# A change to a kernel

A Trainium2 kernel in raw Bass. Each change is traced through the code before it is run; then its result is given, and at the end why.

## The inputs

From the reference program:

~~~python
D_MODEL = 1024
BATCH = 1
SEQ = 1024
DEPTH = 1
CHUNK = 64
Q_BLOCK = 128
HEAD_DIM = 64
N_HEADS_FOX = 8
N_HEADS_DSA = 8
IDX_HEADS = 8
IDX_DIM = 64
TOPK_MAX = 256
ROPE_THETA = 10000.0
N_GROUPS = 4
EXPERTS_PER_GROUP = 8
N_EXPERTS = N_GROUPS * EXPERTS_PER_GROUP
TOP_K_INNER = 2
D_EXPERT = 512
EPS = 1e-6
W_FOX = N_HEADS_FOX * HEAD_DIM
W_DSA = N_HEADS_DSA * HEAD_DIM
IN_SPLITS = (W_FOX, W_FOX, W_FOX, N_HEADS_FOX,
             W_DSA, HEAD_DIM, HEAD_DIM,
             IDX_HEADS * IDX_DIM, IDX_DIM, IDX_HEADS,
             D_MODEL, D_MODEL)
IN_COLS = 3 * W_FOX + N_HEADS_FOX + W_DSA + 2 * HEAD_DIM + IDX_HEADS * IDX_DIM + IDX_DIM + IDX_HEADS + 2 * D_MODEL
POOL_WINDOWS = (2, 4, 8, 16)
POOL_GROUPS = len(POOL_WINDOWS)
POOL_WIDTH = D_MODEL // 2
POOL_GROUP_DIM = POOL_WIDTH // POOL_GROUPS
RNN_WIDTH = D_MODEL
RNN_HEADS = 16
RNN_HEAD_DIM = RNN_WIDTH // RNN_HEADS
RNN_CONV = 4
LRU_C = 8.0
D_FF = 3 * D_MODEL
FFN_CONV = 3
PLE_DIM = 256
N_BRANCH = 2
def setup_inputs(seed=0):
    out = dict(first_inputs(seed))
    for name, value in second_inputs(seed + 1).items():
        if name != "x":
            out[name + "_2"] = value
    return out
def setup_inputs(seed=0):
    import zlib
    import numpy as np
    out = dict(_drawn_inputs(seed))
    spreads = {}
    factors = {'norm1_g': 4.293,
     'b_gate': 8.0,
     'qn_fox': 8.0,
     'kn_fox': 8.0,
     'qn_dsa': 8.0,
     'kn_dsa': 8.0,
     'router_b_grp': 33.189,
     'router_b_exp': 30.842,
     'b_rg_gates_2': 21.748,
     'ffn_conv_b_2': 5.176,
     'g_ple_gate_2': 8.0,
     'g_ple_post_2': 3.818,
     'norm2_g': 3.838,
     'g_mix_pre_2': 2.877,
     'g_mix_post_2': 3.319,
     'pool_scale_2': 3.786,
     'g_ffn_post_2': 3.512}
    for name, (base, spread) in spreads.items():
        noise = np.random.default_rng([zlib.crc32(name.encode()), seed]).standard_normal(out[name].shape)
        drawn = base * np.exp(spread * noise) if base else spread * noise
        out[name] = __import__('jax').numpy.asarray(drawn.astype(out[name].dtype))
    for name, factor in factors.items():
        out[name] = (out[name] * factor).astype(out[name].dtype)
    return out
~~~

## The kernel

This version passes the check below. Parts that the changes do not touch are left out, as marked.

~~~python
from contextlib import ExitStack
import numpy as np
import concourse.bass as bass
from concourse import mybir
F32 = mybir.dt.float32
F32R = mybir.dt.float32r
BF16 = mybir.dt.bfloat16
I32 = mybir.dt.int32
ACT = mybir.ActivationFunctionType
ALU = mybir.AluOpType
AX = mybir.AxisListType
ds = bass.ds
P = 128
D = 1024
T = 1024
KD = D // P
NB = T // P
HALF = 512
HD = 64
NH = 8
TOPK = 256
EPS = 1e-6
SCALE = HD ** -0.5
# ... lines 24 to 54 left out
VECTORS = [
    [("ada_b", 48), ("norm1_g", 8), ("norm2_g", 8), ("b_gate", 16), ("g_mix_pre_2", 8),
# ... lines 57 to 62 left out
VROWS = [sum(n for _, n in t) for t in VECTORS]
# ... lines 64 to 71 left out
ITEMS = [("iq", 4), ("keys", 1), ("dviwfl", 1), ("gates", 16), ("fv", 4), ("qkd", 12), ("proj", 16), ("wout", 8),
         ("pool", 4), ("rx", 8), ("g2", 16), ("rg", 8), ("mix", 16), ("wo", 8),
         ("ffn0", 24), ("ffn1", 24), ("ffn2", 24), ("plep", 2), ("pleg", 8)]
N0 = {}
_at = 0
for _name, _n in ITEMS:
    N0[_name] = _at
    _at += _n
# ... lines 80 to 85 stand in the diff
    return ap.rearrange(f"{' '.join(names)} -> ({' '.join(names)})")
def program(nc, A, out):
    alloc = nc.alloc_sbuf_tensor_at
    sems, suffix = {}, ""
    def S(name):
        if name not in sems:
            sems[name] = nc.alloc_semaphore(name=name + suffix)
        return sems[name]
# ... lines 94 to 102 left out
    o_b = place(98304)
    o_bh, o_bl, o_c = o_b, o_b + 32768, o_b + 65536
# ... lines 105 to 108 left out
    Ah = alloc("Ah", [P, KD, T], F32R, offset=o_ah)
    Al = alloc("Al", [P, KD, T], F32R, offset=o_al)
# ... lines 111 to 113 left out
    TT = alloc("TT", [P, 4, T], F32, offset=o_t)
    def small(name, shape, dt=F32):
        n = int(np.prod(shape[1:])) * (2 if dt == BF16 else 4)
        return alloc(name, shape, dt, offset=place((n + 31) // 32 * 32))
    ident = small("ident", [P, P])
# ... lines 119 to 125 left out
    MOD = small("MOD", [P, 48])
# ... lines 127 to 129 left out
    eps = small("eps", [P, 1])
    bs = small("bs", [P, 10, 8])
    att = small("att", [P, 4, 4])
    gq = small("gq", [P, 13])
    one = small("one", [P, 1])
    small_end = at
    def vec(name, j=0, n=1):
        return VEC[:, VCOL[name] + j:VCOL[name] + j + n]
# ... lines 138 to 150 left out
    trig = alloc("trig", [P, 4, T], F32, offset=o_b + 71936)
    QKD = alloc("QKD", [P, 12, T], F32, offset=o_b)
    IQ = alloc("IQ", [P, 4, T], F32, offset=o_b + 32768)
    KX = alloc("KX", [P, T], F32, offset=o_b + 49152)
    V = alloc("V", [P, NB, 512], F32, offset=o_b + 53248)
    DV = alloc("DV", [P, NB, HD], F32, offset=o_b + 69632)
    SCW = [(b + 1) * P for b in range(NB)]
    SCO = [sum(SCW[:b]) for b in range(NB)]
    SC = alloc("SC", [P, sum(SCW)], F32, offset=o_b + 71680)
    SQ = alloc("SQ", [P, 2, T], F32, offset=o_b + 90112)
    E = alloc("E", [P, 8, T], F32, offset=o_b)
    nF = alloc("nF", [NH, T], F32, offset=o_b + 8192)
    FZ = alloc("FZ", [P, 6, NB, NH], F32, offset=o_b + 16384)
    incl = alloc("incl", [P, P], F32, offset=o_b + 16384 + 2048)
    junk = alloc("junk", [P, T], BF16, offset=o_b + 28672)
    junk_act = alloc("junk_act", [P, T], BF16, offset=o_b + 30720)
# ... lines 167 to 172 stand in the diff
    o_rw = o_t + 12288
    rw = alloc("rw", [P, KD, 36], F32, offset=o_rw)
# ... lines 175 to 178 left out
    SHROW = alloc("SHROW", [P, D], F32, offset=o_b + 45056)
    R = lambda name, shape, off, dt=F32: alloc(name, shape, dt, offset=o_b + 49152 + off)
# ... lines 181 to 251 left out
    acc = [nc.alloc_psum_tensor(f"acc{i}", [P, T], F32) for i in range(2)]
    XX = nc.alloc_psum_tensor("XX", [P, T], F32)
    X = [XX[:, i * HALF:(i + 1) * HALF] for i in range(2)]
    Y = nc.alloc_psum_tensor("Y", [P, T], F32)
# ... lines 256 to 273 left out
    WOUT = A["w_out"][0].rearrange("(k p) n -> p k n", p=P)
# ... lines 275 to 307 left out
    def load(sp, n, r, src, k=KD, m=P, first=False, part=0):
        if not first:
            sp.wait_ge(w_lo, n - 1)
        sp.dma_start(wraw[:, r, 0:k, part:part + m], src).then_inc(w_land[r], 16)
    def load_run(sp, n0, n, src_of, k=KD):
# ... lines 313 to 315 left out
    def split(pool, n, r, land, k=KD, m=P, first=False, hi=whi, lo=wlo):
        ch = chain(pool, "pool")
# ... lines 318 to 322 left out
        pool.tensor_tensor(lo[:, r, 0:k, 0:m], wraw[:, r, 0:k, 0:m], hi[:, r, 0:k, 0:m].bitcast(F32),
                           ALU.subtract).then_inc(w_lo, 1)
    def split_run(pool, n0, n, k=KD):
        ch = chain(pool, "pool")
# ... lines 327 to 352 left out
    def ada_rows(dve, ch, total, rows, k, to=None, first=0):
# ... lines 354 to 358 left out
    def ada_columns(pe, total, cols, n):
# ... lines 360 to 362 left out
        last.then_inc(S("ada_cols"), 1)
    @block.gpsimd
    def _(pool):
        ch = chain(pool, "pool")
# ... lines 367 to 374 left out
        ch(pool.affine_select(out=causb[:], in_=causb[:], compare_op=ALU.is_ge, fill=NEG, base=0,
                              pattern=[[-1, P]], channel_multiplier=1))
        ch(pool.affine_select(out=strict[:], in_=strict[:], compare_op=ALU.is_gt, fill=0.0, base=0,
                              pattern=[[1, P]], channel_multiplier=-1))
        pool.sem_inc(S("setup"), 1)
    @block.sync
    def _(sp):
# ... lines 382 to 389 left out
        for t, tile in enumerate(VECTORS):
            for name, n in tile:
# ... lines 392 to 397 left out
                else:
                    src = flat(A[name])
                    sp.dma_start(vlate[r0:r0 + n, t, :], src.rearrange("(j p) -> j p", p=P)).then_inc(S("vec_in"), 16)
# ... lines 401 to 405 left out
    def _(pe):
        pe.wait_ge(S("setup"), 1)
        pe.wait_ge(S("c_in"), 48)
        pe.transpose(Y[:, HALF:HALF + EARLY_VEC], early[0:EARLY_VEC, :], ident[0:EARLY_VEC, 0:EARLY_VEC])
        pe.transpose(Y[:, 0:KD], crow[0:KD, :], ident[0:KD, 0:KD]).then_inc(S("setup"), 1)
        for b in range(NB):
            pe.wait_ge(S(f"block_in{b}"), 16)
        for m in range(KD):
# ... lines 414 to 416 left out
            for b in range(NB):
                last = pe.transpose(acc[m % 2][:, b * P:(b + 1) * P], xrows[:, b, m * P:(m + 1) * P], ident[:])
# ... lines 419 to 421 left out
        for b in range(NB):
            last = pe.matmul(Y[:, b * P:(b + 1) * P], rootb[:, b, :], ident[:], start=True, stop=True)
        last.then_inc(S("n1_spread"), 1)
        for r in range(2):
            pe.wait_ge(acc_free[r], KD // 2)
        pe.wait_ge(S("ada_sum"), 1)
# ... lines 428 to 445 stand in the diff
        act.dma_start(crow[0:KD, :], flat(A["c"]).rearrange("(j p) -> j p", p=P)).then_inc(S("c_in"), 16)
        for name, n in VECTORS[0][:2]:
# ... lines 448 to 450 left out
        ch(act.activation(cact[:, 0, :], Y[:, 0:KD], ACT.Sigmoid))
        act.sem_inc(S("setup"), 1)
        act.preload_act_table_set("natural_log_exp_and_others")
        for b in range(NB):
            act.wait_ge(S(f"block_in{b}"), 16)
            ch(act.activation(xsq[:], xrows[:, b, :], ACT.Square, accum_out=bs[:, 0, b:b + 1]))
        ch(act.activation(bs[:, 1, :], bs[:, 0, :], ACT.Ln, scale=1.0 / D, bias=eps[:]))
        ch(act.activation(bs[:, 1, :], bs[:, 1, :], ACT.Exp, scale=-0.5))
        act.sem_inc(S("n1_root"), 1)
        for m in range(KD):
            act.wait_ge(S("xT_ps"), m + 1)
            ch(act.activation(C[:, m, :], acc[m % 2][:], ACT.Copy))
# ... lines 463 to 465 left out
    def _(dve):
        ch = chain(dve, "dve")
        dve.wait_ge(S("setup"), 3)
        ch(dve.tensor_tensor(cact[:, 1, :], cact[:, 0, :], Y[:, 0:KD], ALU.mult))
        ch(dve.tensor_copy(VEC[:, 0:EARLY_VEC], Y[:, HALF:HALF + EARLY_VEC]))
        ch(dve.tensor_scalar(bs[:, 4, :], vec("ada_b", 8, 8), 1.0, None, ALU.add))
        dve.sem_inc(S("setup"), 1)
        def rows(q, k):
            dve.wait_ge(S(f"ada_land{k}" if q else f"m_land{k}"), 16)
            end = k == SUMMED[q][-1]
            ada_rows(dve, ch, XX[:], adaraw[q][:, k, :], k, TT[:, 2 + q, :] if end else None, SUMMED[q][0])
# ... lines 477 to 492 left out
        dve.wait_ge(S("ada_cols"), 1)
# ... lines 494 to 498 left out
    def mean_square(tag, src, tmp, wait, summed=0):
# ... lines 500 to 531 left out
        ch = chain(act, "act")
        act.wait_ge(S(mean_done[0]), mean_done[1])
        ch(act.activation(r, Y[:], ACT.Ln, bias=eps[:]))
        ch(act.activation(r, r, ACT.Exp, scale=-0.5))
        act.sem_inc(S(tag + "_root"), 1)
    def newton_step(dve, ch, tag, r, t, to=None):
# ... lines 538 to 556 left out
    def mean_half(pe, h, squares, first, last, done):
        pe.matmul(Y[:, tokens(h)], meanD[:], squares[:, tokens(h)], start=first, stop=last).then_inc(done, 1)
    def root_half(act, tag, r, h, mean, done="_mean"):
        ch = chain(act, "act")
# ... lines 561 to 570 left out
    def high_half(act, tag, m, h, gain):
        act.activation(Ah[:, m, tokens(h)], C[:, m, tokens(h)], ACT.Copy, scale=gain(m)).then_inc(S(tag + "_hi"), 1)
    def low_half(dve, tag, m, h, gain):
        dve.wait_ge(S(tag + "_hi"), KD * h + m + 1)
        dve.scalar_tensor_tensor(Al[:, m, tokens(h)], C[:, m, tokens(h)], gain(m), Ah[:, m, tokens(h)].bitcast(F32),
                                 ALU.mult, ALU.subtract).then_inc(S(tag + "_lo"), 1)
    def split_rows(tag, m, act=None, dve=None, gain=None):
        if act is not None:
            act.activation(Ah[:, m, :], C[:, m, :], ACT.Copy, scale=gain(m)).then_inc(S(tag + "_hi"), 1)
# ... lines 580 to 583 left out
    def normed(tag, src, rstd, gain, shift, dh, dl, wait, keep=False):
        @block.vector
        def _(dve):
            ch = chain(dve, "dve")
            def scale(m):
                ch(dve.scalar_tensor_tensor(src[:, m, :], src[:, m, :], gain(m), rstd, ALU.mult, ALU.mult))
                dve.sem_inc(S(tag + "_scaled"), 1)
            def low(m):
                dve.wait_ge(S(tag + "_hi"), m + 1)
                if shift is None or keep:
                    low_part = dve.tensor_tensor(dl[:, m, :], src[:, m, :], dh[:, m, :].bitcast(F32), ALU.subtract)
                else:
                    low_part = dve.scalar_tensor_tensor(dl[:, m, :], src[:, m, :], shift(m), dh[:, m, :].bitcast(F32),
                                                        ALU.add, ALU.subtract)
                low_part.then_inc(S(tag + "_lo"), 1)
            wait(dve)
            scale(0)
            scale(1)
            for m in range(KD):
                if m + 2 < KD:
                    scale(m + 2)
                low(m)
        @block.scalar
        def _(act):
            for m in range(KD):
                act.wait_ge(S(tag + "_scaled"), m + 1)
                if keep:
                    chain(act, "act")(act.activation(src[:, m, :], src[:, m, :], ACT.Identity, bias=shift(m)))
                if shift is None or keep:
                    high_part = act.activation(dh[:, m, :], src[:, m, :], ACT.Copy)
                else:
                    high_part = act.activation(dh[:, m, :], src[:, m, :], ACT.Identity, bias=shift(m))
                high_part.then_inc(S(tag + "_hi"), 1)
    @block.vector
    def _(dve):
        ch = chain(dve, "dve")
        def scale(m):
            dve.scalar_tensor_tensor(scaled[:, m, :], C[:, m, :], gm[:, 0, m:m + 1], Y[:], ALU.mult, ALU.mult)\
# ... lines 622 to 635 stand in the diff
            dve.scalar_tensor_tensor(Al[:, m, :], scaled[:, m, :], MOD[:, m:m + 1], Ah[:, m, :].bitcast(F32),
                                     ALU.add, ALU.subtract).then_inc(S("n1_lo"), 1)
    @block.scalar
# ... lines 639 to 645 stand in the diff
        ch(dve.tensor_tensor(tmp, x, TT[:, 0, :], ALU.mult))
        ch(dve.tensor_tensor(swapped, swapped, TT[:, 1, :], ALU.mult))
        ch(dve.tensor_tensor(x, tmp, swapped, ALU.add))
    def swap_halves(act, dst, src, done):
        for q in range(4):
            act.dma_start(dst[32 * q:32 * q + 32, :], src[32 * (q ^ 1):32 * (q ^ 1) + 32, :]).then_inc(done, 16)
# ... lines 652 to 655 left out
    row = lambda t, j: t[:, ds(j, 1), :].rearrange("p a n -> p (a n)")
    half = lambda h: slice(HD * (h % 2), HD * (h % 2) + HD)
# ... lines 658 to 663 stand in the diff
    for _g, (_j, _b, _c, _w) in enumerate(dot_pairs):
        for _e in range(2):
# ... lines 666 to 672 left out
    def _(sp):
        for n in (2, 3):
            load(sp, n, n % 2, W1[:, :, C_IQ + n * P:C_IQ + (n + 1) * P])
        load(sp, 4, 0, W1[:, :, C_IK:C_IK + HD], m=HD)
        load(sp, 4, 0, W1[:, :, C_DK:C_DK + HD], m=HD, part=HD, first=True)
        load(sp, 5, 1, W1[:, :, C_DV:C_DV + HD], m=HD)
        load(sp, 5, 1, W1[:, :, C_IW:C_IW + 8], m=8, part=HD, first=True)
        load(sp, 5, 1, W1[:, :, C_FL:C_FL + 8], m=8, part=HD + 8, first=True)
# ... lines 681 to 683 left out
        for j in range(16):
            load(sp, G0 + j, j % 2, W1[:, :, C_G + j * P:C_G + (j + 1) * P])
            if j == 3:
                sp.wait_ge(S("k_norm"), 4)
                swap_halves(sp, E[:, 7, :], KX[:], S("k_swapped"))
            if j >= 4:
                gate_out(j - 4)
        for j in range(4):
            load(sp, V0 + j, j % 2, W1[:, :, C_FV + j * P:C_FV + (j + 1) * P])
# ... lines 693 to 709 left out
    def _(pe):
# ... lines 711 to 714 left out
        def mean_of(src, bank, done):
            for h in range(2):
                last = pe.matmul(bank[:, h * HALF:(h + 1) * HALF], meanH[:], src[:, h * HALF:(h + 1) * HALF],
                                 start=True, stop=True)
            last.then_inc(S(done), 1)
# ... lines 720 to 731 left out
        def between(n, k):
# ... lines 733 to 742 left out
            if n == G0 + 5 and k == 3:
                pe.wait_ge(S("lf_done"), 1)
                pe.wait_ge(S("dots_free0"), len(dot_pairs))
                for b in range(NB):
                    o = Y[0:NH, b * P:(b + 1) * P]
# ... lines 748 to 751 left out
            if V0 < n <= V0 + 4 and k == 2:
# ... lines 753 to 758 left out
                rows_of(E[:, 4 + j % 2, :], P, "v_turned")
            if Q0 < n and k == 3:
                q_mean(n - Q0 - 1)
        def q_mean(j):
            pe.wait_ge(S("q_sq"), j + 1)
            if j == 0:
                pe.wait_ge(S("v_rows"), 5)
# ... lines 766 to 773 stand in the diff
        for j in range(KD):
            pe.wait_ge(S("n1_lo"), j + 1)
            for r in range(2):
                for h in range(2):
                    o, cols = acc[r][:, tokens(h)], tokens(h)
                    pe.matmul(o, whi0[:, r, j, :], Ah[:, j, cols], start=(j == 0), stop=False)
                    pe.matmul(o, whi0[:, r, j, :], Al[:, j, cols], start=False, stop=False)
                    last = pe.matmul(o, wlo0[:, r, j, :], Ah[:, j, cols], start=False, stop=(j == KD - 1))
                if j == KD - 1:
                    last.then_inc(w_used, 1)
            if j == 3:
                pe.wait_ge(S("vec_in"), 16 * N_VEC)
                for t, n in enumerate(VROWS):
                    skip = 0 if t else EARLY_VEC
                    last = pe.transpose(XX[:, t * P + skip:t * P + n], vlate[0:n - skip, t, :], ident[0:n - skip, 0:n - skip])
                last.then_inc(S("setup"), 1)
        for n in range(2, Q0 + 12):
            product(pe, n, n % 2, Ah, Al, free=take(n % 2),
                    m=HD + 16 if n == 5 else P, after=lambda k, n=n: between(n, k))
            if n == 5:
                pe.wait_ge(S("k_norm"), 1)
                mean_of(SQ[:, 0, :], XX, "k_norm")
        q_mean(11)
    @block.scalar
    def _(act):
        ch = chain(act, "act")
        def out_of(n, *parts):
            act.wait_ge(w_used, n + 1)
            for dst, src, func, kw in parts:
                ch(act.activation(dst, src, func, **kw))
# ... lines 804 to 844 left out
        def relus(first, last):
            for g in range(first, last):
                j, b, c, w = dot_pairs[g]
                act.wait_ge(S("dots"), g + 1)
                for e in range(2):
# ... lines 850 to 852 left out
                    ch(act.activation(E[:, u % 4, c:c + w], two_banks[g % 2][:, e * HALF:e * HALF + w], ACT.Relu))
                    act.sem_inc(S(f"dots_free{g % 2}"), 1)
                    act.sem_inc(S("relu"), 1)
        def gate(j):
            act.wait_ge(w_used, G0 + j + 1)
            if j >= 2:
                act.wait_ge(S(f"gates1_st{j % 2}"), 16 * (j // 2))
            ch(act.activation(TT[:, 2 + j % 2, :], acc[j % 2][:], ACT.Sigmoid, bias=vec("b_gate", j)))
            act.sem_inc(acc_free[j % 2], 1)
            act.sem_inc(S("gate_done"), 1)
        def count_above(i):
            act.wait_ge(S("mid"), i + 1)
            for b in BY_ACT:
                ch(act.activation(junk_act[:, 0:SCW[b]], SCb[b], ACT.Sign, bias=bs[:, 2, b - 2:b - 1],
                                  scale=-1.0, accum_out=bs[:, 3, b - 2:b - 1]))
            act.sem_inc(S("signs"), 1)
        def v_rows(j):
            act.wait_ge(S("v_turned"), j + 2)
            ch(act.activation(V[:, :, j * P:(j + 1) * P], rows, ACT.Copy))
            act.sem_inc(S("v_rows"), 1)
        for j in range(3):
# ... lines 874 to 886 stand in the diff
                    count_above(26 + 2 * j + i)
                if j and i == 0:
                    v_rows(j - 1)
            out_of(V0 + j, copy(E[:, 4 + j % 2, :], acc[j % 2][:]))
# ... lines 891 to 895 left out
        def q_out(j):
            if j >= 2:
                act.wait_ge(S("q_normed"), j - 1)
            if Q_TILES[j] == 6:
                act.wait_ge(S("searched"), 2)
            if Q_TILES[j] == 0:
                act.wait_ge(S("nF_st"), 16)
            out_of(Q0 + j, copy(QKD[:, Q_TILES[j], :], acc[j % 2][:]), (SQ[:, j % 2, :], acc[j % 2][:], ACT.Square, {}))
            act.sem_inc(S("q_sq"), 1)
# ... lines 905 to 911 stand in the diff
            act.wait_ge(S("q_normed"), j + 1)
            if j:
                act.wait_ge(S("q_roped"), j)
            swap_halves(act, E[:, 6, :], QKD[:, 8 + j, :], S("q_swapped"))
        for j in range(12):
            q_out(j)
            if j == 1:
                q_root(j)
            if 1 <= j <= 4:
                q_swap(j - 1)
            if j != 1:
                q_root(j)
    @block.vector
    def _(dve):
        ch = chain(dve, "dve")
# ... lines 927 to 929 left out
        for t, n in enumerate(VROWS):
            skip = 0 if t else EARLY_VEC
            ch(dve.tensor_copy(VEC[:, t * P + skip:t * P + n], XX[:, t * P + skip:t * P + n]))
        a, n, u = trig[:, 0, :], trig[:, 1, :], trig[:, 2, :]
        ch(dve.tensor_copy(u, posi[:]))
        ch(dve.tensor_scalar(a, u, vec("freq"), None, ALU.mult))
        ch(dve.tensor_scalar(n, a, 1.0 / TWO_PI, ROUND, ALU.mult, ALU.add))
        ch(dve.tensor_scalar(n, n, ROUND, None, ALU.subtract))
# ... lines 938 to 946 left out
        for j in range(13):
            src = "qn_fox" if j < 4 else "kn_fox" if j < 8 else "qn_dsa" if j < 12 else "kn_dsa"
# ... lines 949 to 953 left out
        z, e, l, t, fz, before = (FZ[:, k, :, :] for k in (0, 1, 2, 3, 4, 5))
# ... lines 955 to 1023 left out
        def ranked(b, above, tied, rank):
            w, c = SCW[b], slice(b - 2, b - 1)
            above, tied, rank = above[:, 0:w], tied[:, 0:w], rank[:, 0:w]
            ch(dve.tensor_scalar(above, SCb[b], high[:, c], None, ALU.is_gt, ALU.add, accum_out=cnt[:, c]))
            ch(dve.tensor_scalar(need[:, c], cnt[:, c], -1.0, float(TOPK), ALU.mult, ALU.add))
            ch(dve.scalar_tensor_tensor(tied, SCb[b], low[:, c], above, ALU.is_ge, ALU.subtract))
            ch(dve.tensor_tensor_scan(rank, tied, above, 0.0, ALU.add, ALU.bypass))
        def masked(b, above, tied, rank):
            w, c = SCW[b], slice(b - 2, b - 1)
            above, tied, rank = above[:, 0:w], tied[:, 0:w], rank[:, 0:w]
            ch(dve.scalar_tensor_tensor(tied, rank, need[:, c], tied, ALU.is_le, ALU.mult))
            ch(dve.tensor_tensor(above, above, tied, ALU.add))
            ch(dve.tensor_scalar(SCb[b], above, 1.0, -NEG, ALU.subtract, ALU.mult))
        def q_norm(j):
            tile = Q_TILES[j]
            dve.wait_ge(S("q_root"), j + 1)
            normalise(QKD[:, tile, :], gq[:, tile:tile + 1], TT[:, 2 + j % 2, :], SQ[:, j % 2, :], two_banks[j % 2][:])
            dve.sem_inc(S("q_normed"), 1)
        def q_rope(j):
            dve.wait_ge(S("q_swapped"), 64 * j + 64)
            rotate(dve, ch, QKD[:, 8 + j, :], E[:, 6, :], E[:, 7, :])
            dve.sem_inc(S("q_roped"), 1)
# ... lines 1046 to 1069 stand in the diff
        sp.wait_ge(w_used, N0["qkd"] + 12)
        def forget_sums(j):
            if j >= 2:
                sp.wait_ge(S("s_max"), 2 * NB * (j - 1))
# ... lines 1074 to 1079 stand in the diff
            if n in (2, 10):
                forget_sums(2 + n // KD)
            if n >= 2:
                sp.wait_ge(S("ada_used"), len(SUMMED[0]) + len(SUMMED[1]) + n - 1)
            ada_load(sp, TT[:, n % 2, :], 2 + n // KD, n % KD, S("ada2_land%d" % (n % 2)))
    @block.tensor
# ... lines 1086 to 1091 stand in the diff
            for c in range(0, SCW[b], HALF):
                w = min(HALF, SCW[b] - c)
# ... lines 1094 to 1103 left out
        def turn(u):
            for s in (2 * u, 2 * u + 1):
                pe.wait_ge(S("p_ready"), s + 1)
                for i, (c, n) in enumerate(groups[s]):
                    g = g0[s] + i
# ... lines 1109 to 1120 stand in the diff
            if b == 0 and 0 <= q < 4:
                pe.wait_ge(S("o_out"), 2 * pair)
                ada_columns(pe, TT[:, 2 + q % 2, :], Y[:, HALF:HALF + KD], q + 3)
            if b == 4 and 0 <= q < 4:
                pe.wait_ge(S("mod_out"), q + 1)
            pe.wait_ge(S("pt_ready"), g0[2 * u + 2])
            for k in range(b + 1):
                for e in range(2):
                    h = 2 * j + e
                    v = V[:, k, h * HD:(h + 1) * HD] if kind == "fox" else DV[:, k, :]
# ... lines 1131 to 1137 stand in the diff
            if u + 2 < len(units):
                scores(u + 2)
# ... lines 1140 to 1144 left out
    def _(dve):
        ch = chain(dve, "dve")
        def biased(s):
            kind, j, b = units[s // 2]
# ... lines 1149 to 1159 stand in the diff
        def scaled(s):
# ... lines 1161 to 1167 stand in the diff
                dve.wait_ge(S("ada2_land%d" % (n % 2)), 16 * (n // 2 + 1))
                ada_rows(dve, ch, TT[:, 2 + q % 2, :], TT[:, n % 2, :], k)
                if k == KD - 1:
# ... lines 1171 to 1182 stand in the diff
            if u + 1 < len(units):
                biased(2 * u + 2)
# ... lines 1185 to 1200 stand in the diff
                g = g0[s] + i
                act.wait_ge(S("p_turned"), g + 1)
                act.activation(PT[s % 4][:, c:c + n, :], X[g % 2][:, 0:n * P].rearrange("p (a b) -> p a b", b=P),
                               ACT.Copy).then_inc(S("pt_ready"), 1)
        def out_of_bank(u):
            kind, j, b = units[u]
            act.wait_ge(S("pv"), u + 1)
# ... lines 1208 to 1214 stand in the diff
            if u + 1 < len(units):
                exps(2 * u + 2)
                exps(2 * u + 3)
            turned(2 * u)
# ... lines 1219 to 1237 stand in the diff
            n = 2 * m + N0["proj"]
            load(sp, n, 0, WPF[:, :, ds(m * P, P)], k=4)
            load(sp, n + 1, 1, WPD[:, :, ds(m * P, P)], k=4)
        def gate_pair(m, r):
            for g in range(2):
# ... lines 1243 to 1249 stand in the diff
            for r in range(2):
# ... lines 1251 to 1256 stand in the diff
            if m:
# ... lines 1258 to 1264 stand in the diff
                sp.dma_start(rw[:, :, N_GRP:], A["router_w_exp"][0].rearrange("(k p) n -> p k n", p=P)).then_inc(S("rt_in"), 16)
                sp.dma_start(rbias[:, 0:N_GRP], A["router_b_grp"].broadcast_to([P, N_GRP])).then_inc(S("rt_in"), 16)
# ... lines 1267 to 1269 left out
        for m in range(KD - 3, KD):
            x1_out(m)
            if m == KD - 2:
                sp.wait_ge(w_used, N0["wout"] + 8)
# ... lines 1274 to 1277 left out
    def _(pool):
        split_run(pool, N0["proj"], 16, k=4)
        split_run(pool, N0["wout"], 8)
    LOGITS = N_GRP + N_EXP
    shift2 = lambda j: MOD[:, 24 + j:25 + j]
    gain2 = lambda m: gm[:, 1, m:m + 1]
    def route(pe, j):
        pe.wait_ge(S("n2_lo"), j + 1)
        for h in range(2):
            o, cols = Y[0:LOGITS, h * HALF:(h + 1) * HALF], slice(h * HALF, (h + 1) * HALF)
            pe.matmul(o, rwh[:, j, :], Ah[:, j, cols], start=(j == 0), stop=False)
            pe.matmul(o, rwh[:, j, :], Al[:, j, cols], start=False, stop=False)
            last = pe.matmul(o, rwl[:, j, :], Ah[:, j, cols], start=False, stop=(j == KD - 1))
# ... lines 1291 to 1319 left out
    def _(dve):
        ch = chain(dve, "dve")
# ... lines 1322 to 1345 left out
        for m in range(KD):
            dve.wait_ge(w_used, N0["wout"] + m + 1)
# ... lines 1348 to 1362 left out
    def _(act):
        ch = chain(act, "act")
        with act.Fori(0, 4) as i:
            for r in range(2):
                m = 2 * i + r
                act.wait_ge(S("merge_sum"), m + 1)
                act.activation(row(Bh, m), TT[:, 2 * r, :], ACT.Copy).then_inc(S("merge_hi"), 1)
        def gained(m):
            act.wait_ge(S("n2_lo"), m + 1)
            act.wait_ge(S("x1T_st"), 16 * (m + 1))
            act.activation(C[:, m, :], C[:, m, :], ACT.Copy, scale=gain2(m)).then_inc(S("n2_gained"), 1)
        act.preload_act_table_set(LN_EXP)
        for m in range(KD):
            if m:
                gained(m - 1)
            if m == KD - 1:
                act.wait_ge(S("shift_row_ps"), 1)
                act.wait_ge(w_used, N0["wout"] + 8)
                act.activation(SHROW[:], XX[:], ACT.Copy).then_inc(S("shift_row"), 1)
# ... lines 1382 to 1436 left out
        ch = chain(act, "act")
# ... lines 1438 to 1442 left out
        ch(act.activation(root2, root2, ACT.Exp, scale=-0.5))
# ... lines 1444 to 1465 left out
        ch = chain(pool, "pool")
# ... lines 1467 to 1473 left out
        ch = chain(dve, "dve")
# ... lines 1475 to 1524 left out
        upto, taken_by, after, before = (rNt[:, k, :] for k in range(4))
# ... lines 1526 to 1588 left out
    def _(sp):
# ... lines 1590 to 1616 left out
        end = last_slot(sp)
# ... lines 1618 to 1624 left out
        sp.wait_ge(S("up_lo"), end * UPS + UPS)
# ... lines 1626 to 1629 left out
    def _(pool):
# ... lines 1631 to 1655 left out
        end = last_slot(pool)
# ... lines 1657 to 1711 left out
    def _(act):
# ... lines 1713 to 1717 left out
        def rows_hi(s):
            act.wait_ge(S("x_turned"), s + 1)
            turned_rows(lambda k, src: act.activation(XTh[:, k, :], src, ACT.Copy).then_inc(S("x_hi"), 1))
        def high_up(s, q, first=False):
# ... lines 1722 to 1724 left out
            act.activation(mhi[:, q, :], mraw[:, q, :], ACT.Copy).then_inc(S("up_hi"), 1)
        def high_down(s, j):
            act.wait_ge(S(f"m_land{UPS + j}"), s * 16 + 16)
            act.wait_ge(S("down_used"), s * 4 + j + 1)
            act.activation(mhi[:, UPS + j, :], mraw[:, UPS + j, :], ACT.Copy).then_inc(S("down_hi"), 1)
        def result(s):
            act.wait_ge(S("down_used"), s * 4 + 8)
            act.wait_ge(S("ys_free"), s + 1)
            act.activation(YO[:], acc[1][:], ACT.Copy).then_inc(S("y_out"), 1)
        def slot(s, first=False, last=False):
# ... lines 1735 to 1745 left out
            act.activation(HTh[:], Y[:, 0:HALF].rearrange("p (m n) -> p m n", m=4), ACT.Copy).then_inc(S("h_hi"), 1)
# ... lines 1747 to 1750 left out
        end = last_slot(act)
# ... lines 1752 to 1754 left out
        slot(end, last=True)
        for j in range(2):
            act.wait_ge(w_land[j], landed[N0["pool"] + j])
            act.activation(whi[:, j, :, :], wraw[:, j, :, :], ACT.Copy).then_inc(S("pool_hi"), 1)
        result(end)
        act.wait_ge(w_land[0], landed[N0["pool"] + 2])
        act.activation(whi2[:, 0, :, :], wraw[:, 0, :, :], ACT.Copy).then_inc(S("pool_hi"), 1)
# ... lines 1762 to 1764 left out
    def _(dve):
# ... lines 1766 to 1790 left out
        def slot(s, first=False, last=False):
# ... lines 1792 to 1805 left out
            dve.tensor_tensor(HTl[:], Y[:, 0:HALF].rearrange("p (m n) -> p m n", m=4), HTh[:].bitcast(F32),
                              ALU.subtract).then_inc(S("h_lo"), 1)
        end = last_slot(dve)
# ... lines 1809 to 1811 left out
        slot(end, last=True)
        def low_pool(j, hi, lo):
            dve.wait_ge(S("pool_hi"), j + 1)
            dve.tensor_tensor(lo, wraw[:, j % 2, :, :], hi.bitcast(F32), ALU.subtract).then_inc(w_lo, 1)
# ... lines 1816 to 1822 left out
        ch = chain(dve, "dve")
# ... lines 1824 to 1835 left out
    def scale_rows(act, b):
        act.wait_ge(S(f"block_in{b}"), 32)
        act.activation(G12[:, 0, b, :], G12[:, 0, b, :], ACT.Copy, scale=WTOK[:, 0, b:b + 1]).then_inc(S("y_scaled"), 1)
# ... lines 1839 to 1873 left out
        ch = chain(pool, "pool")
# ... lines 1875 to 1921 left out
        ch = chain(act, "act")
# ... lines 1923 to 1942 left out
        ch = chain(dve, "dve")
# ... lines 1944 to 2003 left out
    def _(act):
        ch = chain(act, "act")
# ... lines 2006 to 2038 left out
            act.sem_inc(S("mult"), 1)
# ... lines 2040 to 2047 left out
        for j in range(KD):
            if j < 4:
                act.wait_ge(S("pooled"), j + 1)
                act.activation(Bl2[:, j, :], UP[:, j, :], ACT.Copy).then_inc(S("d_hi"), 1)
# ... lines 2052 to 2055 left out
            act.activation(Bh[:, j, :], C[:, j, :], ACT.Copy).then_inc(S("lru_hi"), 1)
    @block.vector
    def _(dve):
        ch = chain(dve, "dve")
# ... lines 2060 to 2067 left out
        def pooled_unit(i):
# ... lines 2069 to 2071 left out
            step = i - (0, 3, 7, 12)[g]
# ... lines 2073 to 2203 left out
        ch = chain(pool, "pool")
# ... lines 2205 to 2245 left out
        product_half(pe, 0, 1, Ah, Al, w_used, after=mean4)
# ... lines 2247 to 2250 left out
        ch = chain(dve, "dve")
# ... lines 2252 to 2267 left out
    def _(act):
        ch = chain(act, "act")
        with act.Fori(0, 4) as i:
            for r in range(2):
                m = 2 * i + r
                act.wait_ge(S("merge_sum"), m + 1)
                act.activation(row(Ah, m), TT[:, 2 * r, :], ACT.Copy).then_inc(S("merge_hi"), 1)
# ... lines 2275 to 2278 left out
        ch = chain(act, "act")
# ... lines 2280 to 2331 left out
        ch = chain(dve, "dve")
# ... lines 2333 to 2384 left out
    for c in range(CH):
        n0 = N0[f"ffn{c}"]
        @block.sync
        def _(sp):
# ... lines 2389 to 2393 left out
            else:
# ... lines 2395 to 2401 left out
                for t in range(2):
                    sp.wait_ge(w_lo, N0["plep"] + t - 1)
                    sp.dma_start(wraw[:, t, :, :].rearrange("p (k m) n -> p k (m n)", k=2),
                                 WPP[:, :, t * HALF:(t + 1) * HALF]).then_inc(w_land[t], 16)
# ... lines 2406 to 2414 left out
        def _(pe):
# ... lines 2416 to 2420 left out
            if c == CH - 1:
                pe.wait_ge(S("p_in"), 16)
                for k in range(2):
                    for b in range(NB):
                        last = pe.transpose(p_banks[k][:, b * P:(b + 1) * P], PR[:, b, k * P:(k + 1) * P], ident[:])
                    last.then_inc(S("p_turned"), 1)
# ... lines 2427 to 2489 left out
        def _(act):
            ch = chain(act, "act")
            with act.Fori(0, 4) as i:
                ch.enter(i, 2)
                for r in range(2):
# ... lines 2495 to 2499 left out
                    act.activation(row(Bh, j), TT[:, 2 * r, :], ACT.Copy).then_inc(S("hid_hi"), 1)
# ... lines 2501 to 2555 left out
    def _(act):
        ch = chain(act, "act")
        for k in range(2):
            act.wait_ge(S("p_turned"), k + 1)
            act.activation(pTh[:, k, :], p_banks[k][:], ACT.Copy).then_inc(S("p_hi"), 1)
# ... lines 2561 to 2606 left out
        ch = chain(dve, "dve")
# ... lines 2608 to 2702 left out
~~~

## The check

Each version is built for the chip and then run in the instruction-level simulator with its race detector on. The run must end, and the outputs must be finite and agree with the reference within bounds. A version can fail by a data race, a semaphore race, a deadlock, NaN or inf, wrong values, a read of memory that it has not written, or a refusal by the build. The simulator fills memory that was never written with NaN and refuses most reads of bytes that still belong to an earlier tile.

## Change 1, to the kernel above

~~~diff
--- before.py
+++ after.py
@@ -80,6 +80,7 @@
 N_VEC = sum(2 if n == 1 else 1 for t in VECTORS for _, n in t) - 1
 EARLY_VEC = 56
 DIRECT = ((), (7,))
+SHIFT_END = (0, 2, 7)
 SUMMED = [[k for k in range(8) if k not in d] for d in DIRECT]
 def flat(ap):
     names = [f"a{i}" for i in range(len(ap.shape))]
@@ -167,6 +168,7 @@
     IK = alloc("IK", [P, T], F32, offset=o_b + 24576)
     nFb = [alloc(f"nFb{h}", [P, T], F32, offset=o_ah + 4096 * h) for h in range(4)]
     Pb = [alloc(f"Pb{i}", [P, T], F32, offset=(o_ah + 16384 if i < 2 else o_al - 8192) + 4096 * i) for i in range(6)]
+    PbV = [alloc(f"PbV{i}", [P, T], F32, offset=o_b + 53248 + 4096 * i) for i in range(4)]
     PT = [alloc(f"PT{i}", [P, NB, P], F32, offset=(o_ah + 24576 if i < 2 else o_b + 81920) + 4096 * i) for i in range(4)]
     OF = alloc("OF", [P, 4, T], F32, offset=o_al + 16384)
     OD = alloc("OD", [P, 4, T], F32, offset=o_b)
@@ -428,18 +430,19 @@
         for m in range(KD):
             last = pe.matmul(acc[0][:, 8 + m:9 + m], TT[:, 2, m * P:(m + 1) * P], one[:], start=True, stop=True)
         last.then_inc(S("ada_cols"), 1)
-        shift = [acc[1][:, 0:1]] + [acc[0][:, HALF + m:HALF + m + 1] for m in range(1, KD)]
-        pe.matmul(acc[0][:, HALF:HALF + KD], ident[:], bs[:, 9, :], start=True, stop=False)
+        shift = [acc[m < 3][:, HALF * (m > 0) + m:HALF * (m > 0) + m + 1] for m in range(KD)]
+        for r in range(2):
+            pe.matmul(acc[r][:, HALF:HALF + KD], ident[:], bs[:, 9, :], start=True, stop=False)
         pe.wait_ge(S("ada_sum"), 2)
+        for k in DIRECT[1]:
+            pe.wait_ge(S(f"ada_land{k}"), 16)
         for m in range(KD):
             pe.matmul(shift[m], TT[:, 3, m * P:(m + 1) * P], one[:], start=(m == 0), stop=False)
-        for k in DIRECT[1]:
-            pe.wait_ge(S(f"ada_land{k}"), 16)
-            for m in range(KD):
+            for k in DIRECT[1]:
                 last = pe.matmul(shift[m], adaraw[1][:, k, m * P:(m + 1) * P], cact[:, 1, k:k + 1],
-                                 start=False, stop=(m in (0, KD - 1)))
-                if m in (0, KD - 1):
-                    last.then_inc(S("ada_cols"), 1)
+                                 start=False, stop=(m in SHIFT_END))
+            if m in SHIFT_END:
+                last.then_inc(S("ada_cols"), 1)
     @block.scalar
     def _(act):
         ch = chain(act, "act")
@@ -622,14 +625,18 @@
                .then_inc(S("n1_scaled"), 1)
         dve.wait_ge(S("n1_spread"), 1)
         dve.wait_ge(S("xT_done"), KD)
+        def shifts(i):
+            m0, m1 = (0, 1, 3, 8)[i:i + 2]
+            src = acc[i < 2][:, HALF * (i > 0) + m0:HALF * (i > 0) + m1]
+            dve.wait_ge(S("ada_cols"), 2 + i)
+            dve.tensor_tensor(MOD[:, m0:m1], src, vec("ada_b", m0, m1 - m0), ALU.add).then_inc(S("n1_shift"), 1)
         scale(0)
-        dve.wait_ge(S("ada_cols"), 2)
-        dve.tensor_tensor(MOD[:, 0:1], acc[1][:, 0:1], vec("ada_b", 0, 1), ALU.add).then_inc(S("n1_shift"), 1)
+        shifts(0)
         scale(1)
-        dve.wait_ge(S("ada_cols"), 3)
-        dve.tensor_tensor(MOD[:, 1:8], acc[0][:, HALF + 1:HALF + 8], vec("ada_b", 1, 7), ALU.add)\
-           .then_inc(S("n1_shift"), 1)
+        shifts(1)
         for m in range(KD):
+            if m == 1:
+                shifts(2)
             if m + 2 < KD:
                 scale(m + 2)
             dve.wait_ge(S("n1_hi"), m + 1)
@@ -639,7 +646,7 @@
     def _(act):
         act.wait_ge(S("n1_spread"), 1)
         for m in range(KD):
-            act.wait_ge(S("n1_shift"), 2 if m else 1)
+            act.wait_ge(S("n1_shift"), 1 + sum(m > end for end in SHIFT_END[:2]))
             act.wait_ge(S("n1_scaled"), m + 1)
             act.activation(Ah[:, m, :], scaled[:, m, :], ACT.Identity, bias=MOD[:, m:m + 1]).then_inc(S("n1_hi"), 1)
     def rotate(dve, ch, x, swapped, tmp):
@@ -658,6 +665,7 @@
     G0, V0, Q0 = N0["gates"], N0["fv"], N0["qkd"]
     Q_TILES = (8, 9, 10, 11, 0, 4, 1, 5, 2, 6, 3, 7)
     two_banks = (Y, XX)
+    q_bank = lambda j: Y if j == 11 else two_banks[j % 2]
     index_units = [(j, b, e) for j in range(4) for b in range(2, NB) for e in range(2)]
     dot_pairs = [(j, b, c, min(HALF, SCW[b] - c)) for j in range(4) for b in range(2, NB) for c in range(0, SCW[b], HALF)]
     relus_of = {}
@@ -766,8 +774,8 @@
             if j == 1:
                 pe.wait_ge(S("searched"), 1)
             if j >= 2:
-                pe.wait_ge(S("q_normed"), j - 1)
-            mean_of(SQ[:, j % 2, :], two_banks[j % 2], "q_mean")
+                pe.wait_ge(S("q_normed"), 11 if j == 11 else j - 1)
+            mean_of(SQ[:, j % 2, :], q_bank(j), "q_mean")
         for r in range(2):
             pe.wait_ge(w_lo, r + 1)
             pe.wait_ge(acc_free[r], take(r))
@@ -874,13 +882,13 @@
             relus(*dots_after(j))
             gate(j)
         for j in range(3, 16):
+            gate(j)
             count_above(2 * j - 6)
             if j == 6:
                 act.wait_ge(S("nF_sum"), 1)
                 ch(act.activation(nF[:], Y[0:NH, :], ACT.Copy, scale=-1.0 / SCALE))
                 act.sem_inc(S("nF_done"), 1)
             count_above(2 * j - 5)
-            gate(j)
         for j in range(4):
             for i in range(2):
                 if 26 + 2 * j + i < SEARCH:
@@ -905,7 +913,7 @@
         def q_root(j):
             act.wait_ge(S("q_mean"), j + 1)
             r = TT[:, 2 + j % 2, :]
-            ch(act.activation(r, two_banks[j % 2][:], ACT.Ln, bias=eps[:]))
+            ch(act.activation(r, q_bank(j)[:], ACT.Ln, bias=eps[:]))
             ch(act.activation(r, r, ACT.Exp, scale=-0.5))
             act.sem_inc(S("q_root"), 1)
         def q_swap(j):
@@ -1046,24 +1054,29 @@
         for b in range(2):
             ch(dve.memset(SCb[b], 0.0))
             ch(dve.memset(SC[0:HD, SCO[b] + b * P + HD:SCO[b] + (b + 1) * P], NEG))
-        for b in range(2, NB - 1):
+        for b in range(2, NB - 2):
             ranked(b, E[:, 0, :], E[:, 1, :], E[:, 3, :])
             masked(b, E[:, 0, :], E[:, 1, :], E[:, 3, :])
-        late = (NB - 1, E[:, 7, :], E[:, 6, :], E[:, 3, :])
-        for j in range(12):
+        late = (E[:, 7, :], E[:, 6, :], E[:, 3, :])
+        for j in range(11):
             q_norm(j)
             if 1 <= j <= 4:
                 q_rope(j - 1)
+            if j == 4:
+                ranked(NB - 2, *late)
+                masked(NB - 2, *late)
             if j == 5:
-                ranked(*late)
+                ranked(NB - 1, *late)
             if j == 6:
-                masked(*late)
+                masked(NB - 1, *late)
                 dve.sem_inc(S("searched"), 1)
     units = [(kind, j, b) for kind in ("fox", "dsa") for j in range(4) for b in range(NB)]
     groups = [[(c, min(4, b + 1 - c)) for c in range(0, b + 1, 4)] for _, _, b in units for _ in range(2)]
     g0 = [sum(len(g) for g in groups[:s]) for s in range(2 * len(units) + 1)]
     nmax, psum = (lambda s: att[:, 0, s % 4:s % 4 + 1]), (lambda s: att[:, 1, s % 4:s % 4 + 1])
     rinv = lambda s: att[:, 2, s % 4:s % 4 + 1]
+    MOVED, SPLIT_OF = 10 * NB, 5 * NB + 4
+    weights_at = lambda s: PbV[s % 6 - 2] if s >= MOVED and s % 6 >= 2 else Pb[s % 6]
     @block.sync
     def _(sp):
         sp.wait_ge(S("nF_st"), 16)
@@ -1074,6 +1087,7 @@
             for h in (2 * j, 2 * j + 1):
                 sp.dma_start(nFb[h % 4][:], nFd[h:h + 1, :].broadcast_to([P, T])).then_inc(S("nF_in"), 16)
         forget_sums(0)
+        sp.wait_ge(S("s_max"), 1)
         forget_sums(1)
         sp.wait_ge(S("q_roped"), 4)
         for n in range(4 * KD):
@@ -1086,6 +1100,8 @@
     def _(pe):
         def scores(u):
             kind, j, b = units[u]
+            if u == 3 * NB:
+                pe.wait_ge(S("q_normed"), 14)
             for e in range(2):
                 pe.wait_ge(acc_free[e], take(e))
             q, k = (QKD[:, j, :], QKD[:, 4 + j, :]) if kind == "fox" else (QKD[:, 8 + j, :], KX[:])
@@ -1109,12 +1125,14 @@
                     if g >= 2:
                         pe.wait_ge(S("pt_ready"), g - 1)
                     for m in range(c, c + n):
-                        last = pe.transpose(X[g % 2][:, (m - c) * P:(m - c + 1) * P], Pb[s % 6][:, m * P:(m + 1) * P],
+                        last = pe.transpose(X[g % 2][:, (m - c) * P:(m - c + 1) * P], weights_at(s)[:, m * P:(m + 1) * P],
                                             ident[:])
                     last.then_inc(S("p_turned"), 1)
         def values(u):
             kind, j, b = units[u]
             pair = u // NB
+            if u == 0:
+                pe.wait_ge(S("q_normed"), 12)
             if pair and b % 4 == 0:
                 pe.wait_ge(S("o_out"), 2 * (pair - 1) + b // 4 + 1)
             q = pair - 2
@@ -1131,7 +1149,7 @@
                     last = pe.matmul(Y[half(e), b * P:(b + 1) * P], v, PT[(2 * u + e) % 4][:, k, :],
                                      start=(k == 0), stop=(k == b))
             last.then_inc(S("pv"), 1)
-        pe.wait_ge(S("q_normed"), 12)
+        pe.wait_ge(S("q_normed"), 11)
         scores(0)
         scores(1)
         for u in range(len(units)):
@@ -1149,11 +1167,15 @@
             w = SCW[b]
             dve.wait_ge(S("s_ps"), s + 1)
             if kind == "fox" and b == 0:
-                dve.wait_ge(S("nF_in"), 16 * max(2 * j + 2, 4))
+                dve.wait_ge(S("nF_in"), 16 * (2 * j + 2))
+            if s == NB:
+                dve.wait_ge(S("nF_in"), 64)
             if s >= 6:
                 dve.wait_ge(S("p_turned"), g0[s - 5])
+            if s == MOVED:
+                dve.wait_ge(S("pv"), 4 * NB)
             bias = nFb[(2 * j + s % 2) % 4][:, 0:w] if kind == "fox" else SCb[b]
-            ch(dve.tensor_tensor_reduce(Pb[s % 6][:, 0:w], acc[s % 2][:, 0:w], bias, -SCALE, 3e38, ALU.add, ALU.min,
+            ch(dve.tensor_tensor_reduce(weights_at(s)[:, 0:w], acc[s % 2][:, 0:w], bias, -SCALE, 3e38, ALU.add, ALU.min,
                                         nmax(s)))
             dve.sem_inc(acc_free[s % 2], 1)
             dve.sem_inc(S("s_max"), 1)
@@ -1161,7 +1183,7 @@
             dve.wait_ge(S("exps"), s + 1)
             ch(dve.reciprocal(rinv(s), psum(s)))
             w = SCW[units[s // 2][2]]
-            dve.tensor_scalar(Pb[s % 6][:, 0:w], Pb[s % 6][:, 0:w], rinv(s), None, ALU.mult).then_inc(S("p_ready"), 1)
+            dve.tensor_scalar(weights_at(s)[:, 0:w], weights_at(s)[:, 0:w], rinv(s), None, ALU.mult).then_inc(S("p_ready"), 1)
         def ada(n):
             q, k = n // KD, n % KD
             if 0 <= q < 4:
@@ -1171,12 +1193,23 @@
                     dve.sem_inc(S("ada_sum"), 1)
             q -= 1
             if k == 3 and 0 <= q < 4:
-                dve.wait_ge(S("ada_cols"), q + 4)
+                dve.wait_ge(S("ada_cols"), q + 5)
                 c = 16 + KD * q
                 ch(dve.tensor_tensor(MOD[:, c:c + KD], Y[:, HALF:HALF + KD], vec("ada_b", c, KD), ALU.add))
                 dve.sem_inc(S("mod_out"), 1)
                 if q == 3:
                     ch(dve.scalar_tensor_tensor(gm[:, 1, :], MOD[:, 32:40], 1.0, vec("norm2_g", 0, 8), ALU.add, ALU.mult))
+        def last_key(step):
+            x, r, t = QKD[:, Q_TILES[11], :], TT[:, 3, :], SQ[:, 1, :]
+            if step == 0:
+                dve.wait_ge(S("q_root"), 12)
+                ch(dve.scalar_tensor_tensor(t, r, -0.5, r, ALU.mult, ALU.mult))
+                ch(dve.scalar_tensor_tensor(t, Y[:], EPS, t, ALU.add, ALU.mult))
+            if step == 1:
+                ch(dve.scalar_tensor_tensor(r, t, 1.5, r, ALU.add, ALU.mult))
+            if step == 2:
+                ch(dve.scalar_tensor_tensor(x, x, gq[:, Q_TILES[11]:Q_TILES[11] + 1], r, ALU.mult, ALU.mult))
+            dve.sem_inc(S("q_normed"), 1)
         biased(0)
         biased(1)
         for u in range(len(units)):
@@ -1185,16 +1218,27 @@
                 biased(2 * u + 3)
             scaled(2 * u)
             scaled(2 * u + 1)
+            if u < 3:
+                last_key(u)
             ada(u - NB)
+            if SPLIT_OF + 1 <= u < SPLIT_OF + 5:
+                j = u - SPLIT_OF - 1
+                dve.wait_ge(S("o_hi"), j + 1)
+                if j == 0:
+                    dve.wait_ge(S("p_turned"), g0[MOVED])
+                dve.tensor_tensor(Al[:, j, :], OF[:, j, :], Ah[:, j, :].bitcast(F32), ALU.subtract)\
+                   .then_inc(S("o_lo"), 1)
     @block.scalar
     def _(act):
         ch = chain(act, "act")
         def exps(s):
             w = SCW[units[s // 2][2]]
             act.wait_ge(S("s_max"), s + 1)
-            act.activation(Pb[s % 6][:, 0:w], Pb[s % 6][:, 0:w], ACT.Exp, bias=nmax(s), scale=-1.0,
+            act.activation(weights_at(s)[:, 0:w], weights_at(s)[:, 0:w], ACT.Exp, bias=nmax(s), scale=-1.0,
                            accum_out=psum(s)).then_inc(S("exps"), 1)
         def turned(s):
+            if s == 3:
+                act.wait_ge(S("q_normed"), 13)
             if s >= 4:
                 act.wait_ge(S("pv"), s // 2 - 1)
             for i, (c, n) in enumerate(groups[s]):
@@ -1208,7 +1252,7 @@
             cols = slice((b - 3) * P, (b + 1) * P)
             dst = OF if kind == "fox" else OD
             act.activation(dst[:, j, cols], Y[:, cols], ACT.Copy).then_inc(S("o_out"), 1)
-        act.wait_ge(S("q_normed"), 12)
+        act.wait_ge(S("q_normed"), 11)
         exps(0)
         exps(1)
         for u in range(len(units)):
@@ -1219,19 +1263,22 @@
             turned(2 * u + 1)
             if u and units[u - 1][2] % 4 == 3:
                 out_of_bank(u - 1)
+            if SPLIT_OF <= u < SPLIT_OF + 4:
+                if u == SPLIT_OF:
+                    act.wait_ge(S("o_out"), 8)
+                act.activation(Ah[:, u - SPLIT_OF, :], OF[:, u - SPLIT_OF, :], ACT.Copy).then_inc(S("o_hi"), 1)
         out_of_bank(len(units) - 1)
         act.wait_ge(S("o_out"), 16)
-        for j in range(8):
-            src = OF if j < 4 else OD
-            act.activation(Ah[:, j, :], src[:, j % 4, :], ACT.Copy).then_inc(S("o_hi"), 1)
+        for j in range(4):
+            act.activation(Ah[:, 4 + j, :], OD[:, j, :], ACT.Copy).then_inc(S("o_hi"), 1)
     @block.vector
     def _(dve):
         ch = chain(dve, "dve")
-        for j in range(8):
-            dve.wait_ge(S("o_hi"), 8 if j == 4 else j + 1)
-            src = OF if j < 4 else OD
-            ch(dve.tensor_tensor(Al[:, j, :], src[:, j % 4, :], Ah[:, j, :].bitcast(F32), ALU.subtract))
-            dve.sem_inc(S("o_lo"), 1)
+        dve.wait_ge(S("o_hi"), 8)
+        dve.wait_ge(S("o_lo"), 4)
+        for j in range(4):
+            dve.tensor_tensor(Al[:, 4 + j, :], OD[:, j, :], Ah[:, 4 + j, :].bitcast(F32), ALU.subtract)\
+               .then_inc(S("o_lo"), 1)
     @block.sync
     def _(sp):
         def weights(m):
@@ -1243,7 +1290,7 @@
                 sp.dma_start(TT[:, 2 * r + g, :], gates1[ds(m * P + g * D, P), :]).then_inc(S(f"gate_in{r}"), 16)
         for m in range(2):
             weights(m)
-        sp.wait_ge(S("o_lo"), 8)
+        sp.wait_ge(S("mod_out"), 4)
         for m in range(2):
             gate_pair(m, m)
         with sp.Fori(1, 4) as i:
@@ -1251,6 +1298,8 @@
                 weights(2 * i + r)
                 sp.wait_ge(S("merged"), 2 * i + r - 1)
                 gate_pair(2 * i + r, r)
+        for m in range(2):
+            load(sp, N0["wout"] + m, m, WOUT[:, :, m * P:(m + 1) * P])
         sp.dma_start(C[:], tiles(x0T)).then_inc(S("x0T_in"), 16)
         def x1_out(m):
             sp.wait_ge(S("x1_done"), m + 1)
@@ -1258,7 +1307,8 @@
                 sp.wait_ge(S("x1T_st"), 16 * m)
             sp.dma_start(x1T[m * P:(m + 1) * P, :], C[:, m, :]).then_inc(S("x1T_st"), 16)
         for m in range(KD):
-            load(sp, N0["wout"] + m, m % 2, WOUT[:, :, m * P:(m + 1) * P])
+            if m >= 2:
+                load(sp, N0["wout"] + m, m % 2, WOUT[:, :, m * P:(m + 1) * P])
             if m == 2:
                 sp.wait_ge(S("merged"), 8)
                 sp.dma_start(rw[:, :, 0:N_GRP], A["router_w_grp"][0].rearrange("(k p) n -> p k n", p=P)).then_inc(S("rt_in"), 16)
~~~

### Trace

1. Hunks in order.
 - `SHIFT_END = (0, 2, 7)`: new constant.
 - `PbV`: four 4096-byte tiles at o_b+53248, over `V`.
 - PE shift matmuls: regrouped by m. They now use `acc[1]` col 0, `acc[1]` cols 513-514 and `acc[0]` cols 515-519, with three `ada_cols` increments.
 - DVE `shifts(i)`: three reads of `acc`, three `n1_shift` increments, the third at `m == 1`.
 - ACT: waits on `n1_shift` follow `SHIFT_END`.
 - `q_bank`: bank `Y` for j=11.
 - `gate(j)`: moved ahead of the counts.
 - `ranked`/`masked` of block 6: moved to j==4. `q_norm(11)` becomes `last_key`.
 - `forget_sums(1)`: held by `s_max`.
 - `q_normed` waits of 11, 12, 13, 14.
 - `weights_at`: differs from `Pb[s % 6]` only for s >= 80.
 - The split of `OF`: moved into units 44 to 48.
 - `gate_pair`: now behind `mod_out`. The first two `wout` loads move earlier.

2. Shift columns on PE. `shift[m] = acc[m < 3][:, HALF*(m>0)+m]`: m=0 gives `acc[1]` col 0; m=1,2 give `acc[1]` 513, 514; m=3..7 give `acc[0]` 515..519. The opening matmul with `ident` and `bs[:, 9, :]` now starts both upper banks, and m=0 starts the lower bank of `acc[1]` with `start=(m == 0)`. No later start falls in a bank with an open partial. Stops fall at 0, 2 and 7, one per bank. `ada_cols` goes 1, then 2, 3, 4.

3. Can DVE read a bank that these matmuls still write? `shifts(0)` reads the lower bank of `acc[1]` at `ada_cols` 2, `shifts(1)` the upper bank at 3, `shifts(2)` the upper bank of `acc[0]` at 4. Each time, PE has left that bank. The slices (0,1), (1,3), (3,8) match. The later wait becomes `q + 5`: q=0 needs the fifth increment, which is the first of `ada_columns`. Closed.

4. ACT: m=0 waits `n1_shift` 1, m=1,2 wait 2, m>=3 waits 3. DVE's second trip issues `shifts(2)` before it waits `n1_hi` 2, so there is no cycle.

5. Who next writes the columns that `shifts(2)` reads? The product loop: `pe.wait_ge(S("n1_lo"), j + 1)`, then for r=0, h=1 `pe.matmul(o, whi0[:, r, j, :], Ah[:, j, cols], start=(j == 0), ...)` with `o = acc[0][:, tokens(1)]`. The half-split `tokens(h)` covers columns 512..1023, so 515..519 are overwritten on the j=0 trip.

6. DVE order by hand: `scale(0)`, `shifts(0)`, `scale(1)`, `shifts(1)`; m=0: `scale(2)`, wait `n1_hi` 1, write `Al[:, 0, :]` with `.then_inc(S("n1_lo"), 1)`; m=1: `shifts(2)`, which reads `acc[0][:, 515:520]`. So `n1_lo` reaches 1 before `shifts(2)` has been issued. `n1_hi` 1 needs only `n1_shift` 1 and `n1_scaled` 1, so ACT does not supply the order either.

7. Does another wait hold PE back? The printed ones are `w_lo` r+1 (the pool's weight split), `acc_free[r]` at `take(r)`, and `n1_lo`. The `acc_free` values awaited here count ACT's copies of `acc` into `C`, which come before `shifts(2)`, so they do not speak for it. Some PE lines ahead of the loop are left out, but they are unchanged. Before the change `n1_shift` stopped at 2, so a wait for its third increment would have hung the passing version. Hence no unseen wait is for that third increment, and likely none covers `shifts(2)` in another way. The engines are independent streams ordered only by semaphores, as the Trainium skill's architecture page states. The first three matmuls in `acc[0]`'s lower bank give time, not order.

8. Formerly both MOD additions stood ahead of the m loop, so the in-order DVE finished them before `n1_lo` 1. That still covers `shifts(0)` and `shifts(1)`. Only the third read is exposed: PE's write to `acc[0]` upper and DVE's read of that bank are unordered. The skill's PSUM page also calls a TensorE write beside a VectorE read in one bank and quadrant a collision. This is a finding.

9. Last key tile. `q_mean(11)` writes `Y` after `q_normed` 11, so `q_norm(10)`, the last reader of `Y`, is done. Step 0 reads `Y` and raises 12; `values(0)` waits 12 before writing `Y`. Step 1 reads `SQ[:, 1]` at o_b+94208, which is also `PT[3]`; `turned(3)` waits 13. Step 2 finishes `QKD[7]`; `scores(24)` waits 14. The three steps run at u=0, 1, 2 ahead of those needs. PE `values(0)` needs step 0, which needs only scores 0 and 1 beforehand. No cycle.

10. Late ranking. Block 6 at j==4 uses `E` rows 7, 6, 3 after `q_rope(3)`, the last rope. ACT writes QKD tile 6 only after `searched` 2, and tiles 3 and 7 follow on the same queue. Closed.

11. `nF_in`: two loads give 32, and the next two wait for `s_max` 1, so the wait for 32 at s=0 has one meaning. At s=8 DVE waits 64; `forget_sums(2)` needs `s_max` 16, after that. `forget_sums(3)` stands behind n=9's `ada_used` wait, met at u=15, after `biased(32)` has waited 96. Closed.

12. `PbV` covers o_b+53248 to 69632, exactly `V`; `DV` starts at 69632. First use is s=82, after DVE's `pv` 32 wait at s=80, so every fox read of `V` is over. `Al[:, 0:4]` covers `Pb[2..5]`; DVE waits `p_turned` g0[80] at u=45, and later s with s%6>=2 use `PbV`. `Ah[:, 0:4]` covers `nFb`, last read at s=63. `o_hi` 1 comes at ACT's u=44, one unit ahead of DVE's wait. Closed.

13. `gate_pair` after `mod_out` 4: by then ada rows (n=31, u=39) and PE's columns (`ada_cols` 8, consumed at u=43) are done, so `TT` is free. The early `wout` loads keep their `w_lo` n-1 waits.

14. Weighing: the attention changes hold. The fault met first, and the only one found, is in the opening block: `shifts(2)` reads `acc[0][:, 515:520]` after the increment that frees PE to overwrite it. Missing order exists on every schedule, whatever values the read happens to obtain, so the forecast is a data race on PSUM, reported by the race detector.

Verdict before the run: it fails with a data race (chance of passing: 5 in 100).

### Result

The version failed with a data race.

~~~text
PsumBankConflict: PSUM bank conflict (core 0): DVE READ(acc0) and the earlier PE WRITE(acc0) both use PSUM bank 1, partitions 0-31, and nothing orders them: the earlier instruction is PE instruction #106 and engine DVE is only synchronized with PE instructions through #100.
Prior Instruction I-965 :  PE Matmult out=[dt.float32@acc0_set+512:[[1024, 128], [1, 512]]] in=[dt.float32r@Ah_52_set+512:[[8192, 128], [1, 512]], dt.float32r@wlo0_85_set:[[2048, 128], [1, 128]]] start_tensor_calc=False stop_tensor_calc=False tile_size=(128, 128) tile_position=(0, 0) 
Current Instruction I-599 : DVE TensorTensor wait:S[ada_cols]>=4 out=[dt.float32@MOD_66_set+3:[[48, 128], [1, 5]]] in=[dt.float32@acc0_set+515:[[1024, 128], [1, 5]], dt.float32@VEC_65_set+3:[[384, 128], [1, 5]]] op=AluOpType.add  update:S[n1_shift]++1
~~~

## Trying a fix

Steps 5 to 8 found this fault. Prior I-965 is PE's `wlo0` matmult into `acc0` from column 512; current I-599 is `shifts(2)`, reading column 515 on behind `ada_cols` 4. PE must wait for `n1_shift` 3 before entering that bank. Waiting there preserves DVE's new order; the earlier reads precede `n1_lo` 1.

~~~diff
--- before.py
+++ after.py
@@ -784,4 +784,6 @@
             for r in range(2):
                 for h in range(2):
+                    if (j, r, h) == (0, 0, 1):
+                        pe.wait_ge(S("n1_shift"), 3)
                     o, cols = acc[r][:, tokens(h)], tokens(h)
                     pe.matmul(o, whi0[:, r, j, :], Ah[:, j, cols], start=(j == 0), stop=False)
~~~

The third `n1_shift` increment is attached to the exposed read, so PE cannot start the upper bank of `acc[0]` before it. DVE reaches that read with `n1_hi` 1 and `ada_cols` 4; both come without this product loop, so no cycle arises. All three increments are DVE's, and none follows the counted third. The remaining risk is a later fault in the large attention change that this early stop hid, perhaps through left-out lines; a pass is likely. Chance of passing: 84 in 100.

The patched version passed the check.

The run confirms that the patch closes the race, and that the early stop had hidden no second fault that the simulator finds; the patched version was not run on a chip. It cures the fault: PE's first entry into the upper bank of `acc[0]` now follows the read. It gives up PE's freedom to enter that bank, or to issue the matmuls queued behind that entry, before `shifts(2)` ends. Calling `shifts(2)` ahead of the m=0 `n1_lo` increment would also do, at the cost of DVE's later placement.

## Why change 1 failed

The rule is that a TensorE write and a VectorE read in one PSUM bank and quadrant need an order. It comes from the message, and the Trainium skill's PSUM page agrees: such a pair at the same time raises `PSUM_COLLISION`. Before the change both MOD additions preceded every `n1_lo` increment on DVE. A chip is exposed to a collision or to overwritten shifts; whether its timing hits is not run.

The trace in hindsight. The forecast before the run was right. Steps 5 to 7 decided it. Step 7 leaned partly on left-out PE lines; the message settles that doubt, since a PE wait that covered the read would have kept the write behind it.

Step 12 is false in "First use is s=82": 80 % 6 is 2, so `weights_at(80)` is already `PbV[0]`. The `pv` wait for `4 * NB`, 32, at `s == MOVED` stands before that write, so its conclusion holds.

The patched version keeps the attention changes of steps 9 to 13, and its pass supports closing them in the simulator.

To carry over. When a PSUM read is moved later into a loop, check whether a semaphore raised earlier in that loop already lets TensorE write anywhere in the bank on those quadrants, and find the first wait that truly implies the read is done.
